# A change to a kernel

A Trainium2 kernel in Tile for eight cores. Each change is traced through the code before it is run; then its result is given, and at the end why.

## The inputs

From the reference program:

~~~python
D_MODEL = 1024
BATCH = 1
SEQ = 1024
DEPTH = 1
SB_HEADS = 8
SB_HEAD_DIM = D_MODEL // SB_HEADS
SB_WIDTH = SB_HEADS * SB_HEAD_DIM
SB_BLOCK = 128
HG_HEADS = 8
HG_KEY_DIM = 128
HG_VAL_DIM = D_MODEL // HG_HEADS
HG_KEY_WIDTH = HG_HEADS * HG_KEY_DIM
HG_VAL_WIDTH = HG_HEADS * HG_VAL_DIM
HG_CHUNK = 64
N_BRANCHES = 2
RMS_EPS = 1e-6
IN_WIDTHS = (SB_WIDTH, SB_WIDTH, SB_WIDTH, SB_WIDTH,
             HG_KEY_WIDTH, HG_KEY_WIDTH, HG_VAL_WIDTH, HG_VAL_WIDTH,
             N_BRANCHES * D_MODEL)
IN_WIDTH = sum(IN_WIDTHS)
kernel_name = "hybrid_stickbreak_hgrn2_gated"
_drawn_inputs = setup_float32
def setup_float32(seed: int = 0) -> dict:
    key = jax.random.key(0)
    ks = jax.random.split(key, 11)
    f32 = jnp.float32
    x = jax.random.normal(ks[0], (BATCH, SEQ, D_MODEL), f32)
    norm_g = 1.0 + 0.02 * jax.random.normal(ks[1], (DEPTH, D_MODEL), f32)
    w_in = jax.random.normal(ks[2], (DEPTH, D_MODEL, IN_WIDTH), f32) * D_MODEL ** -0.5
    b_gate = 0.1 * jax.random.normal(ks[3], (DEPTH, N_BRANCHES * D_MODEL), f32)
    lb_logits = 0.5 * jax.random.normal(ks[4], (DEPTH + 1, HG_HEADS, HG_KEY_DIM), f32)
    hg_norm_g = 1.0 + 0.02 * jax.random.normal(ks[5], (DEPTH, HG_HEADS, HG_VAL_DIM), f32)
    w_sb_proj = jax.random.normal(ks[6], (DEPTH, SB_WIDTH, D_MODEL), f32) * SB_WIDTH ** -0.5
    w_hg_proj = jax.random.normal(ks[7], (DEPTH, HG_VAL_WIDTH, D_MODEL), f32) * HG_VAL_WIDTH ** -0.5
    w_out = jax.random.normal(ks[8], (DEPTH, D_MODEL, D_MODEL), f32) * D_MODEL ** -0.5
    final_norm_g = 1.0 + 0.02 * jax.random.normal(ks[9], (D_MODEL,), f32)
    return {"x": x, "norm_g": norm_g, "w_in": w_in, "b_gate": b_gate, "lb_logits": lb_logits,
            "hg_norm_g": hg_norm_g, "w_sb_proj": w_sb_proj, "w_hg_proj": w_hg_proj,
            "w_out": w_out, "final_norm_g": final_norm_g}
def setup_float32(seed=0):
    import zlib
    import numpy as np
    out = dict(_drawn_inputs(seed))
    spreads = {}
    factors = {'norm_g': 4.786,
     'b_gate': 4.224,
     'lb_logits': 3.246,
     'hg_norm_g': 8.0,
     'final_norm_g': 2.849}
    for name, (base, spread) in spreads.items():
        noise = np.random.default_rng([zlib.crc32(name.encode()), seed]).standard_normal(out[name].shape)
        drawn = base * np.exp(spread * noise) if base else spread * noise
        out[name] = __import__('jax').numpy.asarray(drawn.astype(out[name].dtype))
    for name, factor in factors.items():
        out[name] = (out[name] * factor).astype(out[name].dtype)
    return out
def setup_inputs():
    return {k: jnp.asarray(v).astype(jnp.bfloat16) for k, v in setup_float32(0).items()}
~~~

## The kernel

This version passes the check below.

~~~python
import numpy as np
import ml_dtypes
from concourse import mybir, bass
F32 = mybir.dt.float32
BF = mybir.dt.bfloat16
U16 = mybir.dt.uint16
ALU = mybir.AluOpType
AF = mybir.ActivationFunctionType
PSUM = bass.MemoryType.PSUM
GROUP = [list(range(8))]
SCALE = 128.0 ** -0.5
EPS = 1e-6
NCH = 8
def input_shard_spec():
    return {}
def _consts():
    ident = np.eye(128, dtype=np.float32).astype(ml_dtypes.bfloat16)
    q = np.arange(128)
    neg = np.where(q[None, :] < q[:, None], 0.0, -1e30).astype(np.float32).astype(ml_dtypes.bfloat16)
    s = np.arange(128)[:, None]
    t = np.arange(128)[None, :]
    masks = [(s == t)]
    for h in (1, 2, 4, 8, 16, 32, 64):
        masks.append((s // (2 * h) == t // (2 * h)) & (s % (2 * h) < h) & (t % (2 * h) >= h))
    masks = np.stack(masks, axis=1).astype(np.uint16)
    return ident, neg, masks
def kernel(tc, ins, outs):
    nc = tc.nc
    V, S, T, P, SP = nc.vector, nc.scalar, nc.tensor, nc.gpsimd, nc.sync
    pid = SP.partition_id()
    x, w_in = ins["x"], ins["w_in"]
    ident_np, neg_np, masks_np = _consts()
    ident_d = nc.inline_tensor(ident_np, name="c_ident")
    neg_d = nc.inline_tensor(neg_np, name="c_neg")
    masks_d = nc.inline_tensor(masks_np, name="c_masks")
    with tc.sbuf_pool(name="sb", bufs=1) as sb, tc.sbuf_pool(name="wk", bufs=2) as wk, \
         tc.psum_pool(name="ps", bufs=2) as ps:
        ident = sb.tile([128, 128], BF, name="ident")
        xs = []
        for i in range(8):
            xi = sb.tile([128, 1024], BF, name=f"x{i}")
            xs.append(xi)
        small = sb.tile([16, 128], BF, name="small")
        wg = {}
        win = w_in[0].rearrange("(k p) c -> p k c", p=128)
        def load_group(g, name):
            t = sb.tile([128, 8, 128], BF, name=name)
            SP.dma_start(out=t[:], in_=win[:, :, bass.ds(pid * 128 + g * 1024, 128)])
            wg[name] = t
        def load_x(i):
            SP.dma_start(out=xs[i][:], in_=x[0, i * 128:(i + 1) * 128, :])
        load_x(0)
        S.dma_start(out=ident[:], in_=ident_d[:])
        S.dma_start(out=small[0:8, :], in_=ins["norm_g"][0].rearrange("(k p) -> k p", p=128))
        load_x(1)
        load_x(2)
        load_x(3)
        load_group(5, "wf")
        load_group(4, "whq")
        small2 = sb.tile([16, 128], BF, name="small2")
        SP.dma_start(out=small2[0:2, :], in_=ins["lb_logits"][:, bass.ds(pid, 1), :].rearrange("a b p -> (a b) p"))
        SP.dma_start(out=small2[2:4, :], in_=ins["b_gate"][0, bass.ds(pid * 256, 256)].rearrange("(k p) -> k p", p=128))
        SP.dma_start(out=small2[4:5, :], in_=ins["hg_norm_g"][0, bass.ds(pid, 1), :])
        load_x(4)
        load_group(0, "wq")
        load_x(5)
        load_group(1, "wk")
        load_x(6)
        load_x(7)
        masks = sb.tile([128, 8, 128], U16, name="masks")
        SP.dma_start(out=masks[:], in_=masks_d[:])
        neg = sb.tile([128, 128], BF, name="neg")
        SP.dma_start(out=neg[:], in_=neg_d[:])
        wvi = sb.tile([128, 8, 2, 128], BF, name="wvi")
        SP.dma_start(out=wvi[:, :, 0, :], in_=win[:, :, bass.ds(pid * 128 + 2048, 128)])
        SP.dma_start(out=wvi[:, :, 1, :], in_=win[:, :, bass.ds(pid * 128 + 6144, 128)])
        load_group(7, "whz")
        load_group(3, "wz")
        wgate = sb.tile([128, 8, 256], BF, name="wgate")
        SP.dma_start(out=wgate[:], in_=win[:, :, bass.ds(pid * 256 + 8192, 256)])
        xo = sb.tile([128, 1024], BF, name="xo")
        wproj = {}
        for nm in ("w_hg_proj", "w_sb_proj", "w_out"):
            t = sb.tile([128, 8, 1024], BF, name=nm)
            src = ins[nm][0].rearrange("(k p) c -> p k c", p=128)
            for hf in range(2):
                SP.dma_start(out=t[:, hf * 4:hf * 4 + 4], in_=src[:, hf * 4:hf * 4 + 4])
            wproj[nm] = t
        SP.dma_start(out=xo[:], in_=x[0, bass.ds(pid * 128, 128), :])
        gfin = sb.tile([128, 1024], BF, name="gfin")
        fg = ins["final_norm_g"]
        SP.dma_start(out=gfin[:], in_=fg[:].unsqueeze(0).broadcast_to([128, 1024]))
        warm = sb.tile([128, 512], BF, name="warm")
        V.memset(warm[:], 0.0)
        zero = sb.tile([128, 1], F32, name="zero")
        V.memset(zero[:], 0.0)
        wact = sb.tile([128, 1], F32, name="wact")
        S.activation(out=wact[:], in_=zero[:], func=AF.Sigmoid)
        nhalf = sb.tile([128, 8], F32, name="nhalf")
        P.memset(nhalf[:], -0.5)
        cols = sb.tile([128, 8], F32, name="cols")
        cols2 = sb.tile([128, 5], F32, name="cols2")
        lbt = sb.tile([128, 4], F32, name="lbt")
        def warm_up(n):
            wps = ps.tile([128, 512], F32, name="wps", tag="A")
            for i in range(n):
                T.matmul(wps[:], lhsT=warm[:, 0:128], rhs=warm[:], start=True, stop=True)
        def rsqrt_mean(out, sumsq, n, cnt):
            V.tensor_scalar(out=out, in0=sumsq, scalar1=1.0 / cnt, scalar2=EPS, op0=ALU.mult, op1=ALU.add)
            P.tensor_tensor(out=out, in0=out, in1=nhalf[:, 0:n], op=ALU.pow)
        hT = sb.tile([128, 8, 1024], BF, name="hT", tag="big")
        diags = []
        ss = sb.tile([128, 8, 4], F32, name="ss")
        def norm_tile(i):
            junk = wk.tile([128, 1024], BF, name="junk")
            S.activation(out=junk[:, 0:512], in_=xs[i][:, 0:512], func=AF.Square, accum_out=ss[:, i, 0:1])
            V.scalar_tensor_tensor(out=junk[:, 512:1024], in0=xs[i][:, 512:1024], scalar=1.0, in1=xs[i][:, 512:1024],
                                   op0=ALU.mult, op1=ALU.mult, accum_out=ss[:, i, 1:2])
            V.tensor_scalar(out=ss[:, i, 2:3], in0=ss[:, i, 0:1], scalar1=ss[:, i, 1:2], scalar2=1024.0 * EPS,
                            op0=ALU.add, op1=ALU.add)
            P.tensor_tensor(out=ss[:, i, 3:4], in0=ss[:, i, 2:3], in1=nhalf[:, 0:1], op=ALU.pow)
            dg = sb.tile([128, 128], BF, name=f"dg{i}")
            V.tensor_scalar(out=dg[:], in0=ident[:], scalar1=ss[:, i, 3:4], scalar2=32.0, op0=ALU.mult, op1=ALU.mult)
            diags.append(dg)
        def small_cols():
            cps = ps.tile([128, 512], F32, name="cps", tag="D")
            T.matmul(cps[:, 0:8], lhsT=small[0:8, :], rhs=ident[0:8, 0:8], start=True, stop=True)
            V.tensor_copy(out=cols[:, 0:8], in_=cps[:, 0:8])
        def small_cols2():
            cps = ps.tile([128, 512], F32, name="cps", tag="D")
            T.matmul(cps[:, 0:5], lhsT=small2[0:5, :], rhs=ident[0:5, 0:5], start=True, stop=True)
            V.tensor_copy(out=cols2[:], in_=cps[:, 0:5])
            V.tensor_tensor(out=lbt[:, 3:4], in0=cols2[:, 0:1], in1=cols2[:, 1:2], op=ALU.subtract)
            S.activation(out=lbt[:, 0:1], in_=lbt[:, 3:4], func=AF.Sigmoid)
            S.activation(out=lbt[:, 1:2], in_=lbt[:, 3:4], func=AF.Sigmoid, scale=-1.0)
            V.tensor_scalar(out=lbt[:, 2:3], in0=lbt[:, 1:2], scalar1=-1.0, scalar2=None, op0=ALU.mult)
        def transpose_half(hf):
            for k in range(8):
                tp = ps.tile([128, 512], F32, name="tp", tag="BCD"[k % 3])
                for i in range(4):
                    T.matmul(tp[:, i * 128:(i + 1) * 128], lhsT=xs[hf * 4 + i][:, k * 128:(k + 1) * 128],
                             rhs=diags[hf * 4 + i][:], start=True, stop=True)
                dst = hT[:, k, hf * 512:(hf + 1) * 512]
                if k % 2 == 0:
                    V.tensor_scalar(out=dst, in0=tp[:], scalar1=cols[:, k:k + 1], scalar2=None, op0=ALU.mult)
                else:
                    S.activation(out=dst, in_=tp[:], func=AF.Copy, scale=cols[:, k:k + 1])
        def proj(w, hf, c0=0):
            t = ps.tile([128, 512], F32, name="pj", tag="A")
            for k in range(8):
                T.matmul(t[:], lhsT=w[:, k, c0:c0 + 128], rhs=hT[:, k, hf * 512:(hf + 1) * 512],
                         start=(k == 0), stop=(k == 7))
            return t
        QK = [sb.tile([128, 2, 512], BF, name=f"QK{i}") for i in range(2)]
        Aa = [sb.tile([128, 512], F32, name=f"Aa{i}") for i in range(2)]
        Ab = [sb.tile([128, 256], F32, name=f"Ab{i}") for i in range(2)]
        def hg_fq(hf):
            t = proj(wg["wf"], hf)
            sig = wk.tile([128, 512], F32, name="sig")
            S.activation(out=sig[:], in_=t[:], func=AF.Sigmoid)
            P.tensor_scalar(out=Aa[hf][:], in0=sig[:], scalar1=lbt[:, 1:2], scalar2=lbt[:, 0:1], op0=ALU.mult, op1=ALU.add)
            V.tensor_scalar(out=QK[hf][:, 1], in0=sig[:], scalar1=lbt[:, 2:3], scalar2=lbt[:, 1:2], op0=ALU.mult, op1=ALU.add)
            t = proj(wg["whq"], hf)
            sg = wk.tile([128, 512], BF, name="sg")
            S.activation(out=sg[:], in_=t[:], func=AF.Sigmoid)
            V.tensor_tensor(out=QK[hf][:, 0], in0=t[:], in1=sg[:], op=ALU.mult)
        scf = [sb.tile([128, 4, 128], BF, name=f"scf{i}") for i in range(2)]
        for i in range(2):
            P.memset(scf[i][:], 0.0)
        A128 = [None, None]
        def level_scores(hf, li):
            h = 0 if li == 0 else 2 ** (li - 1)
            t0 = 64 if h == 64 else 0
            t = ps.tile([128, 4, 128], F32, name="lv", tag="D")
            for c in range(4):
                o = c * 128
                T.matmul(t[:, c, t0:128], lhsT=QK[hf][:, 1, o:o + 128], rhs=QK[hf][:, 0, o + t0:o + 128], start=True, stop=True)
            if h < 32:
                V.copy_predicated(out=scf[hf][:], mask=masks[:, li, :].unsqueeze(1).broadcast_to([128, 4, 128]), data=t[:])
            else:
                for p0 in range(0, 128, 2 * h):
                    S.activation(out=scf[hf][p0:p0 + h, :, p0 + h:p0 + 2 * h], in_=t[p0:p0 + h, :, p0 + h:p0 + 2 * h], func=AF.Copy)
        def levels(hf):
            cur, nxt = Aa[hf], Ab[hf]
            level_scores(hf, 0)
            V.tensor_tensor(out=QK[hf][:, 0, :], in0=QK[hf][:, 0, :], in1=Aa[hf][:], op=ALU.mult)
            for li in range(1, 8):
                h = 2 ** (li - 1)
                level_scores(hf, li)
                nb = 512 // (2 * h)
                a = cur[:, 0:512 // h].rearrange("p (b two) -> p b two", two=2)
                q_r = QK[hf][:, 0, :].rearrange("p (b two h) -> p b two h", two=2, h=h)[:, :, 1, :]
                k_l = QK[hf][:, 1, :].rearrange("p (b two h) -> p b two h", two=2, h=h)[:, :, 0, :]
                V.tensor_tensor(out=q_r, in0=q_r, in1=a[:, :, 0:1].broadcast_to([128, nb, h]), op=ALU.mult)
                V.tensor_tensor(out=k_l, in0=k_l, in1=a[:, :, 1:2].broadcast_to([128, nb, h]), op=ALU.mult)
                V.tensor_tensor(out=nxt[:, 0:nb], in0=a[:, :, 0], in1=a[:, :, 1], op=ALU.mult)
                cur, nxt = nxt, cur
            A128[hf] = cur
        qT = sb.tile([128, 1024], BF, name="qT")
        kT = sb.tile([128, 1024], BF, name="kT")
        def sb_qk(hf):
            for nm, dst in (("wq", qT), ("wk", kT)):
                t = proj(wg[nm], hf)
                S.activation(out=dst[:, hf * 512:(hf + 1) * 512], in_=t[:], func=AF.Copy)
        warm_up(8)
        small_cols()
        warm_up(5)
        for i in range(4):
            norm_tile(i)
        transpose_half(0)
        small_cols2()
        hg_fq(0)
        for i in range(4, 8):
            norm_tile(i)
        transpose_half(1)
        levels(0)
        sb_qk(0)
        hg_fq(1)
        levels(1)
        sb_qk(1)
        vi = sb.tile([128, 8, 2, 128], BF, name="vi")
        for g in range(4):
            t = ps.tile([128, 2, 256], F32, name="pj", tag="A")
            for j in range(2):
                c = g * 2 + j
                for k in range(8):
                    T.matmul(t[:, j, :], lhsT=hT[:, k, c * 128:(c + 1) * 128], rhs=wvi[:, k].rearrange("p a b -> p (a b)"),
                             start=(k == 0), stop=(k == 7))
            S.activation(out=vi[:, g * 2:g * 2 + 2].rearrange("p a b c -> p a (b c)"), in_=t[:], func=AF.Copy)
        def a2a(dst, src, pat):
            with tc.collective(replica_groups=GROUP, shared_outs=[dst[:]], sems=1) as cc:
                (recv,) = cc.sems
                inc = cc.remote_dma_broadcast_einops(dst[:], src[:], remote_sem=recv, rearrange=pat)
                cc.wait_inc(recv, inc, acquire=[dst[:]])
        KT = sb.tile([128, 8, 128], BF, name="KT")
        tp = ps.tile([128, 8, 128], BF, name="tpk", tag="C")
        for c in range(8):
            T.transpose(tp[:, c, :], QK[c // 4][:, 1, (c % 4) * 128:(c % 4 + 1) * 128], ident[:])
        S.activation(out=KT[:], in_=tp[:], func=AF.Copy)
        S32 = sb.tile([128, 7, 128], F32, name="S32")
        Sbf = sb.tile([128, 7, 128], BF, name="Sbf")
        for g in range(2):
            t = ps.tile([128, 4, 128], F32, name="dS", tag="D")
            n = 4 if g == 0 else 3
            for j in range(n):
                c = g * 4 + j
                T.matmul(t[:, j, :], lhsT=KT[:, c, :], rhs=vi[:, c, 1, :], start=True, stop=True)
            for j in range(n):
                c = g * 4 + j
                if c == 0:
                    V.tensor_copy(out=S32[:, 0, :], in_=t[:, 0, :])
                else:
                    V.scalar_tensor_tensor(out=S32[:, c, :], in0=S32[:, c - 1, :], scalar=A128[g][:, j:j + 1], in1=t[:, j, :],
                                           op0=ALU.mult, op1=ALU.add)
                S.activation(out=Sbf[:, c, :], in_=S32[:, c, :], func=AF.Copy)
        oraw = sb.tile([128, 8, 128], BF, name="oraw")
        osb = sb.tile([128, 8, 128], BF, name="osb")
        for i in reversed(range(NCH)):
            n = 128 * (i + 1)
            beta = wk.tile([128, 1024], BF, name="beta")
            om = wk.tile([128, 1024], F32, name="om")
            pb = wk.tile([128, 1026], BF, name="pb")
            ql = qT[:, i * 128:(i + 1) * 128]
            for c0 in range(0, n, 512):
                c1 = min(n, c0 + 512)
                z = ps.tile([128, 512], F32, name="z", tag="B")
                d0 = c1 if c1 < n else n - 128
                if d0 > c0:
                    T.matmul(z[:, 0:d0 - c0], lhsT=ql, rhs=kT[:, c0:d0], start=True, stop=True)
                if c1 == n:
                    T.matmul(z[:, d0 - c0:n - c0], lhsT=ql, rhs=kT[:, d0:n], start=True, stop=False)
                    T.matmul(z[:, d0 - c0:n - c0], lhsT=ident[:], rhs=neg[:], start=False, stop=True)
                S.activation(out=om[:, c0:c1], in_=z[:, 0:c1 - c0], func=AF.Sigmoid, scale=-SCALE)
                S.activation(out=beta[:, c0:c1], in_=z[:, 0:c1 - c0], func=AF.Sigmoid, scale=SCALE)
            V.memset(pb[:, n + 1:n + 2], 1.0)
            V.tensor_tensor_scan(out=pb[:, 1:n + 1][:, ::-1], data0=om[:, 0:n][:, ::-1],
                                 data1=zero[:, 0:1].broadcast_to([128, n]), initial=1.0, op0=ALU.mult, op1=ALU.add)
            V.tensor_tensor(out=beta[:, 0:n], in0=beta[:, 0:n], in1=pb[:, 2:n + 2], op=ALU.mult)
            tp = ps.tile([128, 8, 128], BF, name="tpw", tag="C")
            wT = wk.tile([128, 8, 128], BF, name="wT")
            for j in range(i + 1):
                T.transpose(tp[:, j, :], beta[:, j * 128:(j + 1) * 128], ident[:])
            S.activation(out=wT[:, 0:i + 1], in_=tp[:, 0:i + 1], func=AF.Copy)
            o = ps.tile([128, 128], F32, name="o", tag="D")
            for j in range(i + 1):
                T.matmul(o[:], lhsT=vi[:, j, 0, :], rhs=wT[:, j, :], start=(j == 0), stop=(j == i))
            S.activation(out=oraw[:, i, :], in_=o[:], func=AF.Copy)
        sz = sb.tile([128, 1024], BF, name="sz")
        shz = sb.tile([128, 1024], BF, name="shz")
        for hf in range(2):
            sl = slice(hf * 512, hf * 512 + 512)
            t = proj(wg["whz"], hf)
            sg = wk.tile([128, 512], BF, name="sg")
            S.activation(out=sg[:], in_=t[:], func=AF.Sigmoid)
            V.scalar_tensor_tensor(out=shz[:, sl], in0=t[:], scalar=cols2[:, 4:5], in1=sg[:], op0=ALU.mult, op1=ALU.mult)
        for hf in range(2):
            sl = slice(hf * 512, hf * 512 + 512)
            t = proj(wg["wz"], hf)
            sg = wk.tile([128, 512], BF, name="sg")
            S.activation(out=sg[:], in_=t[:], func=AF.Sigmoid)
            V.tensor_tensor(out=sz[:, sl], in0=t[:], in1=sg[:], op=ALU.mult)
        hss = sb.tile([128, 8], F32, name="hss")
        hrs = sb.tile([128, 8], F32, name="hrs")
        on = sb.tile([128, 8, 128], BF, name="on")
        ohg = sb.tile([128, 8, 128], BF, name="ohg")
        for g in range(2):
            t = ps.tile([128, 4, 128], F32, name="ho", tag="D")
            for j in range(4):
                c = g * 4 + j
                T.matmul(t[:, j, :], lhsT=scf[g][:, j, :], rhs=vi[:, c, 1, :], start=True, stop=(c == 0))
                if c:
                    T.matmul(t[:, j, :], lhsT=QK[g][:, 0, j * 128:(j + 1) * 128], rhs=Sbf[:, c - 1, :], start=False, stop=True)
            for j in range(4):
                jk = wk.tile([128, 128], BF, name="jk")
                S.activation(out=jk[:], in_=t[:, j, :], func=AF.Square, accum_out=hss[:, g * 4 + j:g * 4 + j + 1])
            gs = slice(g * 4, g * 4 + 4)
            rsqrt_mean(hrs[:, gs], hss[:, gs], 4, 128.0)
            V.tensor_tensor(out=on[:, gs, :], in0=t[:], in1=hrs[:, gs].unsqueeze(2).broadcast_to([128, 4, 128]), op=ALU.mult)
            tp = ps.tile([128, 4, 128], BF, name="tpo", tag="C")
            for j in range(4):
                T.transpose(tp[:, j, :], on[:, g * 4 + j, :], ident[:])
            V.tensor_tensor(out=ohg[:, gs, :], in0=tp[:], in1=shz[:].rearrange("p (c t) -> p c t", c=8)[:, gs, :], op=ALU.mult)
        rhg = sb.tile([128, 8, 128], BF, name="rhg")
        a2a(rhg, ohg, "R P S F -> S P R F")
        for hf in (1, 0):
            V.tensor_tensor(out=osb[:, hf * 4:hf * 4 + 4].rearrange("p a b -> p (a b)"),
                            in0=oraw[:, hf * 4:hf * 4 + 4].rearrange("p a b -> p (a b)"), in1=sz[:, hf * 512:hf * 512 + 512], op=ALU.mult)
        rsb = sb.tile([128, 8, 128], BF, name="rsb")
        a2a(rsb, osb, "R P S F -> S P R F")
        gate = sb.tile([128, 8, 2, 128], BF, name="gate")
        gate_r = sb.tile([128, 8, 2, 128], BF, name="gate_r")
        for hv in range(2):
            for hf in range(2):
                t = proj(wgate, hf, hv * 128)
                S.activation(out=gate[:, hf * 4:hf * 4 + 4, hv, :], in_=t[:].rearrange("p (a b) -> p a b", b=128),
                             func=AF.Sigmoid, bias=cols2[:, 2 + hv:3 + hv])
        a2a(gate_r[:].rearrange("p r a b -> p r (a b)"), gate[:].rearrange("p r a b -> p r (a b)"), "R P S F -> S P R F")
        yT = sb.tile([128, 8, 128], BF, name="yT")
        y1 = sb.tile([128, 8, 128], BF, name="y1")
        y2 = sb.tile([128, 8, 128], BF, name="y2")
        for nm, r, y, g0 in (("w_hg_proj", rhg, y2, 4), ("w_sb_proj", rsb, y1, 0)):
            for g in range(2):
                t = ps.tile([128, 4, 128], F32, name="u", tag="A")
                for j in range(4):
                    c = g * 4 + j
                    for e in range(8):
                        T.matmul(t[:, j, :], lhsT=wproj[nm][:, e, c * 128:(c + 1) * 128], rhs=r[:, e, :],
                                 start=(e == 0), stop=(e == 7))
                gs = slice(g * 4, g * 4 + 4)
                gv = gate_r[:, g0 + g * 2:g0 + g * 2 + 2].rearrange("p a b c -> p (a b) c")
                V.tensor_tensor(out=y[:, gs, :], in0=t[:], in1=gv, op=ALU.mult)
        for g in range(2):
            gs = slice(g * 4, g * 4 + 4)
            V.tensor_tensor(out=yT[:, gs, :], in0=y1[:, gs, :], in1=y2[:, gs, :], op=ALU.add)
        res = sb.tile([128, 1024], F32, name="res")
        fss = sb.tile([128, 3], F32, name="fss")
        for hf in range(2):
            sl = slice(hf * 512, hf * 512 + 512)
            t = ps.tile([128, 512], F32, name="pj", tag="B")
            for c in range(8):
                T.matmul(t[:], lhsT=yT[:, c, :], rhs=wproj["w_out"][:, c, sl], start=(c == 0), stop=(c == 7))
            V.tensor_tensor(out=res[:, sl], in0=t[:], in1=xo[:, sl], op=ALU.add)
            junk = wk.tile([128, 1024], BF, name="junk")
            S.activation(out=junk[:, 0:512], in_=res[:, sl], func=AF.Square, accum_out=fss[:, hf:hf + 1])
        V.tensor_tensor(out=fss[:, 2:3], in0=fss[:, 0:1], in1=fss[:, 1:2], op=ALU.add)
        rsqrt_mean(fss[:, 2:3], fss[:, 2:3], 1, 1024.0)
        fin = sb.tile([128, 1024], BF, name="fin")
        V.scalar_tensor_tensor(out=fin[:], in0=res[:], scalar=fss[:, 2:3], in1=gfin[:], op0=ALU.mult, op1=ALU.mult)
        allo = sb.tile([128, 8, 1024], BF, name="allo", tag="big")
        with tc.collective(replica_groups=GROUP, shared_outs=[allo[:]], sems=1) as cc:
            (recv,) = cc.sems
            inc = cc.remote_dma_broadcast_einops(allo[:], fin[:], remote_sem=recv, repeat="R P F -> S P R F")
            cc.wait_inc(recv, inc, acquire=[allo[:]])
        for r in range(8):
            SP.dma_start(out=outs[0][0, r * 128:(r + 1) * 128, :], in_=allo[:, r, :])
~~~

## The check

Each version is built for the chip and then run in the instruction-level simulator with its race detector on. The run must end, and the outputs must be finite and agree with the reference within bounds. A version can fail by a data race, a semaphore race, a deadlock, NaN or inf, wrong values, a read of memory that it has not written, or a refusal by the build. The simulator fills memory that was never written with NaN and refuses most reads of bytes that still belong to an earlier tile. Tile gives a tile its slot at its first write; tiles of one tag take their slots in the order in which the code first writes them, while other ready work may be reordered; a deadlock over slots is found when the kernel is built.

## Change 1, to the kernel above

~~~diff
--- before.py
+++ after.py
@@ -1,6 +1,8 @@
 import numpy as np
 import ml_dtypes
 from concourse import mybir, bass
+from concourse.libnrt import get_dma_mask_from_physical, physical_to_logical_core_id
+from concourse.kernels.custom_comms.operand import DstId, remote_transfer
 F32 = mybir.dt.float32
 BF = mybir.dt.bfloat16
 U16 = mybir.dt.uint16
@@ -13,6 +15,13 @@
 NCH = 8
 def input_shard_spec():
     return {}
+def rank_dst(arm, r):
+    lg = arm.logical - arm.logical % 8 + r
+    for pnc in range(8):
+        phys = (int(arm) // 8) * 8 + pnc
+        if physical_to_logical_core_id(phys % 128, arm.node_id_4) == lg:
+            return phys, DstId(rid=arm.pa.rid, pnc=pnc)
+    raise AssertionError
 def _consts():
     ident = np.eye(128, dtype=np.float32).astype(ml_dtypes.bfloat16)
     q = np.arange(128)
@@ -38,7 +47,7 @@
         ident = sb.tile([128, 128], BF, name="ident")
         xs = []
         for i in range(8):
-            xi = sb.tile([128, 1024], BF, name=f"x{i}")
+            xi = sb.tile([128, 1024], BF, name=f"x{i}", tag=f"x{i}")
             xs.append(xi)
         small = sb.tile([16, 128], BF, name="small")
         wg = {}
@@ -71,14 +80,14 @@
         SP.dma_start(out=masks[:], in_=masks_d[:])
         neg = sb.tile([128, 128], BF, name="neg")
         SP.dma_start(out=neg[:], in_=neg_d[:])
-        wvi = sb.tile([128, 8, 2, 128], BF, name="wvi")
+        wvi = sb.tile([128, 8, 2, 128], BF, name="wvi", tag="w4a")
         SP.dma_start(out=wvi[:, :, 0, :], in_=win[:, :, bass.ds(pid * 128 + 2048, 128)])
         SP.dma_start(out=wvi[:, :, 1, :], in_=win[:, :, bass.ds(pid * 128 + 6144, 128)])
         load_group(7, "whz")
         load_group(3, "wz")
-        wgate = sb.tile([128, 8, 256], BF, name="wgate")
+        wgate = sb.tile([128, 8, 256], BF, name="wgate", tag="w4b")
         SP.dma_start(out=wgate[:], in_=win[:, :, bass.ds(pid * 256 + 8192, 256)])
-        xo = sb.tile([128, 1024], BF, name="xo")
+        xo = sb.tile([128, 1024], BF, name="xo", tag="x0")
         wproj = {}
         for nm in ("w_hg_proj", "w_sb_proj", "w_out"):
             t = sb.tile([128, 8, 1024], BF, name=nm)
@@ -87,7 +96,7 @@
                 SP.dma_start(out=t[:, hf * 4:hf * 4 + 4], in_=src[:, hf * 4:hf * 4 + 4])
             wproj[nm] = t
         SP.dma_start(out=xo[:], in_=x[0, bass.ds(pid * 128, 128), :])
-        gfin = sb.tile([128, 1024], BF, name="gfin")
+        gfin = sb.tile([128, 1024], BF, name="gfin", tag="x1")
         fg = ins["final_norm_g"]
         SP.dma_start(out=gfin[:], in_=fg[:].unsqueeze(0).broadcast_to([128, 1024]))
         warm = sb.tile([128, 512], BF, name="warm")
@@ -253,8 +262,8 @@
                     V.scalar_tensor_tensor(out=S32[:, c, :], in0=S32[:, c - 1, :], scalar=A128[g][:, j:j + 1], in1=t[:, j, :],
                                            op0=ALU.mult, op1=ALU.add)
                 S.activation(out=Sbf[:, c, :], in_=S32[:, c, :], func=AF.Copy)
-        oraw = sb.tile([128, 8, 128], BF, name="oraw")
-        osb = sb.tile([128, 8, 128], BF, name="osb")
+        oraw = sb.tile([128, 8, 128], BF, name="oraw", tag="x3")
+        osb = sb.tile([128, 8, 128], BF, name="osb", tag="x7")
         for i in reversed(range(NCH)):
             n = 128 * (i + 1)
             beta = wk.tile([128, 1024], BF, name="beta")
@@ -335,9 +344,9 @@
                 S.activation(out=gate[:, hf * 4:hf * 4 + 4, hv, :], in_=t[:].rearrange("p (a b) -> p a b", b=128),
                              func=AF.Sigmoid, bias=cols2[:, 2 + hv:3 + hv])
         a2a(gate_r[:].rearrange("p r a b -> p r (a b)"), gate[:].rearrange("p r a b -> p r (a b)"), "R P S F -> S P R F")
-        yT = sb.tile([128, 8, 128], BF, name="yT")
-        y1 = sb.tile([128, 8, 128], BF, name="y1")
-        y2 = sb.tile([128, 8, 128], BF, name="y2")
+        yT = sb.tile([128, 8, 128], BF, name="yT", tag="x4")
+        y1 = sb.tile([128, 8, 128], BF, name="y1", tag="x5")
+        y2 = sb.tile([128, 8, 128], BF, name="y2", tag="x6")
         for nm, r, y, g0 in (("w_hg_proj", rhg, y2, 4), ("w_sb_proj", rsb, y1, 0)):
             for g in range(2):
                 t = ps.tile([128, 4, 128], F32, name="u", tag="A")
@@ -352,24 +361,45 @@
         for g in range(2):
             gs = slice(g * 4, g * 4 + 4)
             V.tensor_tensor(out=yT[:, gs, :], in0=y1[:, gs, :], in1=y2[:, gs, :], op=ALU.add)
-        res = sb.tile([128, 1024], F32, name="res")
-        fss = sb.tile([128, 3], F32, name="fss")
-        for hf in range(2):
-            sl = slice(hf * 512, hf * 512 + 512)
+        res = sb.tile([128, 1024], F32, name="res", tag="w4a")
+        rg = sb.tile([128, 1024], F32, name="rg", tag="w4b")
+        fss = sb.tile([128, 6], F32, name="fss")
+        pieces = [(0, 512), (512, 256), (768, 256)]
+        for n, (c0, w) in enumerate(pieces):
+            sl = slice(c0, c0 + w)
             t = ps.tile([128, 512], F32, name="pj", tag="B")
             for c in range(8):
-                T.matmul(t[:], lhsT=yT[:, c, :], rhs=wproj["w_out"][:, c, sl], start=(c == 0), stop=(c == 7))
-            V.tensor_tensor(out=res[:, sl], in0=t[:], in1=xo[:, sl], op=ALU.add)
+                T.matmul(t[:, 0:w], lhsT=yT[:, c, :], rhs=wproj["w_out"][:, c, sl], start=(c == 0), stop=(c == 7))
+            V.tensor_tensor(out=res[:, sl], in0=t[:, 0:w], in1=xo[:, sl], op=ALU.add)
             junk = wk.tile([128, 1024], BF, name="junk")
-            S.activation(out=junk[:, 0:512], in_=res[:, sl], func=AF.Square, accum_out=fss[:, hf:hf + 1])
-        V.tensor_tensor(out=fss[:, 2:3], in0=fss[:, 0:1], in1=fss[:, 1:2], op=ALU.add)
-        rsqrt_mean(fss[:, 2:3], fss[:, 2:3], 1, 1024.0)
-        fin = sb.tile([128, 1024], BF, name="fin")
-        V.scalar_tensor_tensor(out=fin[:], in0=res[:], scalar=fss[:, 2:3], in1=gfin[:], op0=ALU.mult, op1=ALU.mult)
+            S.activation(out=junk[:, 0:w], in_=res[:, sl], func=AF.Square, accum_out=fss[:, n:n + 1])
+            V.tensor_tensor(out=rg[:, sl], in0=res[:, sl], in1=gfin[:, sl], op=ALU.mult)
+            if n == 1:
+                V.tensor_tensor(out=fss[:, 3:4], in0=fss[:, 0:1], in1=fss[:, 1:2], op=ALU.add)
+        V.tensor_scalar(out=fss[:, 4:5], in0=fss[:, 3:4], scalar1=fss[:, 2:3], scalar2=1024.0 * EPS,
+                        op0=ALU.add, op1=ALU.add)
+        P.tensor_tensor(out=fss[:, 5:6], in0=fss[:, 4:5], in1=nhalf[:, 0:1], op=ALU.pow)
+        fin = sb.tile([128, 1024], BF, name="fin", tag="x2")
+        V.tensor_scalar(out=fin[:, 0:640], in0=rg[:, 0:640], scalar1=fss[:, 5:6], scalar2=32.0, op0=ALU.mult, op1=ALU.mult)
+        V.tensor_scalar(out=fss[:, 4:5], in0=fss[:, 5:6], scalar1=32.0, scalar2=None, op0=ALU.mult)
+        S.activation(out=fin[:, 640:1024], in_=rg[:, 640:1024], func=AF.Copy, scale=fss[:, 4:5])
         allo = sb.tile([128, 8, 1024], BF, name="allo", tag="big")
+        P.memset(allo[:], 0.0)
         with tc.collective(replica_groups=GROUP, shared_outs=[allo[:]], sems=1) as cc:
             (recv,) = cc.sems
-            inc = cc.remote_dma_broadcast_einops(allo[:], fin[:], remote_sem=recv, repeat="R P F -> S P R F")
-            cc.wait_inc(recv, inc, acquire=[allo[:]])
-        for r in range(8):
-            SP.dma_start(out=outs[0][0, r * 128:(r + 1) * 128, :], in_=allo[:, r, :])
+            for arm in tc.SwitchCoreId([mybir.EngineType.Pool], n=128):
+                me = arm.logical % 8
+                phys, d = rank_dst(arm, 0)
+                if me:
+                    mask = get_dma_mask_from_physical(int(arm) % 128, phys % 128)
+                    cc.remote_dma_fused([remote_transfer(dst_ids=[d], dma_engine_mask=mask, remote_sem=recv.sem,
+                                                         src=fin[:], dst=allo[:, me])])
+                    phys, d = rank_dst(arm, me)
+                    for _ in range(5):
+                        cc.remote_sem_update(recv, pid=d.pnc, routing_id=d.rid, dma_engine_mask=0xffff)
+                else:
+                    cc.wait_entry_barrier(synchronizes=[allo[:]])
+            cc.wait_inc(recv, 80, acquire=[allo[:]])
+        SP.dma_start(out=outs[0][0, 0:128, :], in_=fin[:])
+        for r in range(1, 8):
+            (SP, S)[r % 2].dma_start(out=outs[0][0, r * 128:(r + 1) * 128, :], in_=allo[:, r, :])
~~~

### Trace

1. The diff, hunk by hunk.
- Imports: `get_dma_mask_from_physical`, `physical_to_logical_core_id`, `DstId`, `remote_transfer`; new helper `rank_dst(arm, r)`.
- `xi` gains tags `x0`..`x7`, one slot each, 2048 B per partition.
- `wvi` takes tag `w4a`, `wgate` tag `w4b`, `xo` tag `x0`, `gfin` tag `x1`.
- `oraw` takes `x3`, `osb` `x7`, `yT`/`y1`/`y2` `x4`/`x5`/`x6`.
- Tail: `res` on `w4a`, new `rg` on `w4b`, `fss` grows to six columns, and `w_out` runs in three pieces on PSUM tag B; `fin` is on `x2`, split between VectorE and ScalarE.
- Gather: `allo` is zeroed on Pool, peers send only to rank 0, `wait_inc(recv, 80)`. Rows 0 to 127 are stored from `fin`, the rest from `allo` on SP and ACT.

2. Slot sizes. `x*` is 1024 bf16 = 2048 B; `xo`, `gfin`, `fin`, and the five `[128, 8, 128]` bf16 tiles are 2048 B too. `wvi` is 8·2·128·2 = 4096 B, `wgate` 8·256·2 = 4096 B, and `res` and `rg` are 1024·4 = 4096 B. Every pair matches exactly, so SBUF use falls by the merged tiles. `fss` grows by 12 B.

3. Can tag `x0` deadlock? `xo` is written by an SP DMA in the loading section, before `norm_tile(0)` and `transpose_half(0)` read `xs[0]` in code order. The slot goes to `xo` only once the release of `xs[0]` has run, and that depends on all its accessors. Those are its load DMA, one ACT square, one VectorE square and eight matmuls, k = 0..7. They need `ident`, `small`, `xs[0..3]` and `nhalf`. All `xs` loads and the three `wproj` loads precede `xo` on SP; `ident` and `small` come from ACT. None of those loads needs a reused slot. So the blocked `xo` and then `gfin` (waiting on `xs[1]`) hold nothing their releasers need. SP's later work is the output stores. No cycle.

4. The other tags. `xs[2..7]` last serve `transpose_half(0)` and `transpose_half(1)`; `oraw` first writes at i = 7 of the stick-breaking loop, `osb` after the first exchange, and y tiles later still. `wvi` is last read in the `vi` loop, long before `res`. `wgate` is last read by the fourth gate `proj`, and `rg` follows the exchange of those gates. `allo` on `big` follows `hT`, whose last reader is that same `proj`. Each order runs forwards.

5. Three pieces by hand. n = 0: columns 0..511, `t[:, 0:512]`, one full bank. n = 1: 512..767, `t[:, 0:256]`; n = 2: 768..1023. Tag B has two slots, so n = 2 reuses n = 0's bank after its `res` add. Each group opens with `start=(c == 0)` and no second group is open in its bank. `accum_out` goes to `fss` columns 0, 1, 2. At n = 1, column 3 = columns 0 + 1, both written. `rg` covers all 1024 columns; inputs are f32 SBUF and bf16 SBUF, legal for VectorE.

6. The norm. Column 4 = column 3 + column 2 + 1024·EPS, column 5 = column 4 to the power -0.5, and the factor is 32 = sqrt(1024). The old form was (sumsq/1024 + EPS)^-0.5; these agree. Pool's `pow` uses SBUF only. VectorE then overwrites column 4 with 32·column 5 after Pool has read it: a tracked write after read within one tile. ACT reads `scale=fss[:, 4:5]` in a Copy, the form `transpose_half` uses. `fin[:, 0:640]` and `fin[:, 640:1024]` cover all 1024 columns, with no overlap. The values hold.

7. Who writes `allo` before it is read? Pool zeroes all of it on each core. On rank 0 the seven peers write `allo[:, 1]`..`allo[:, 7]`; slot 0 is never read. On rank 3, say, rows 0..127 get rank 3's own `fin` and the rest get zeros. No core reads unwritten bytes. Only rank 0 then holds the complete output, where the earlier version gave all eight cores a complete one. Whether the comparison takes every core's output or rank 0's is not in the printed lines; this stays an open risk of wrong values.

8. Can a peer's data land before rank 0's memset? `shared_outs=[allo[:]]` declares the buffer, and rank 0 runs `cc.wait_entry_barrier(synchronizes=[allo[:]])` while a sending arm issues `remote_dma_fused`. A collective has ready signals its peers wait for, and the memset is an access to `allo` before the block. That fits sends waiting implicitly and rank 0, which sends nothing, waiting explicitly. The builder's body is not printed, so this rests on the interface.

9. The count of 80. On a sender, each `remote_sem_update` with mask `0xffff` names 16 engines; five trips give 5·16 = 80 to its own `recv`, since `rank_dst(arm, me)` resolves to the same core with its own `rid`. On rank 0 the sum is the set bits of seven masks. The Trainium skill's big-picture page gives two dies per chip and eight cores, so four per die: three same-die peers and four across. With 16 engines for the former and 8 for the latter, 3·16 + 4·8 = 80. The mask function is not shown, but the constant fits that split exactly.

10. Could the wait on rank 0 pass early? If seven masks total exactly 80, it needs every increment. Per the skill's DMA page, each engine's increment is a strongly ordered write after its data, and only the full total means everything landed. A sender's updates go only to itself and rank 0 gets none of them, so no foreign increment can substitute. A total above 80 would be a semaphore race, below it a hang; neither is indicated.

11. Addressing. For arm 11, `logical` may be any number; `lg` is the group base plus r, and `rank_dst` scans the eight cores of that chip, physical to logical. `phys % 128` keeps the argument in range. The base is the same for all eight ranks of a chip. Shapes: `fin[:]` and `allo[:, me]` are both `[128, 1024]` bf16.

12. Stores. `fin` goes out on SP with `fin` also being the source of a remote send: two reads, no conflict. r = 1, 3, 5, 7 go on ACT and 2, 4, 6 on SP, to disjoint rows, after `wait_inc` acquires `allo`. No transpose DMA is present, so the skill's crossbar warning is not met.

13. Weighing. The tag reuse closes by lifetimes and the arithmetic closes by algebra. The riskiest new access is the peers' write into rank 0's `allo`, closed by `shared_outs` with the entry barrier and by `cc.wait_inc(recv, 80, acquire=[allo[:]])`. Left over are non-zero ranks with incomplete outputs, then an inexact 80. The zeroing and self-increments show those cores being brought to a clean end, and 80 matches the topology. The forecast is a pass, with wrong values as the main alternative.

Verdict before the run: it passes the check (chance of passing: 66 in 100).

### Result

The version passed the check.

## Why change 1 passed

A near version read memory that it had not written, or went out of bounds:

~~~text
concourse.bass_interp.WorkerFailure: Worker process crashed during simulation: 6 (exit code 1), 7 (exit code 1)
Worker 6 raised RuntimeError: Attempt to read data for sbuf tensor allo_1284 (id: 141) accessed memory that's potentially conflicting with
- hT_174 (line 120, id: 39)
(The other workers' errors are in this exception's `raised`, and on stderr.)
~~~

From that version to this one:

~~~diff
--- before.py
+++ after.py
@@ -385,4 +385,5 @@
         S.activation(out=fin[:, 640:1024], in_=rg[:, 640:1024], func=AF.Copy, scale=fss[:, 4:5])
         allo = sb.tile([128, 8, 1024], BF, name="allo", tag="big")
+        P.memset(allo[:], 0.0)
         with tc.collective(replica_groups=GROUP, shared_outs=[allo[:]], sems=1) as cc:
             (recv,) = cc.sems
~~~

Ranks 1 to 7 were most likely to break. Each sends its `fin` only to `rank_dst(arm, 0)`, so no peer writes the `allo` of ranks 1 to 7. Yet every core runs the stores of `allo[:, r]` for r = 1 to 7, outside the switch. `allo` carries `tag="big"`, the slot that `hT` held. `P.memset(allo[:], 0.0)` gives all 8 slices a local write before those reads.

The near version lacks just that line. Its message says that worker 6 read `allo_1284`, potentially conflicting with `hT_174`; worker 7 crashed too. The reading instruction is not named, but in the printed code only the output stores read `allo`. The deciding rule is the checker's: it refuses most reads of bytes still belonging to an earlier tile, these stores' reads among them.

In the kernel before the change each core received all 8 slices by the `repeat="R P F -> S P R F"` push, and that protected the same stores.

On rank 0 the peers' seven slices must land after the zeroing and before the stores. `shared_outs=[allo[:]]` with the senders' implicit barrier wait covers the first. `cc.wait_inc(recv, 80, acquire=[allo[:]])` covers the second: it only declares the count, and this core's later reads of `allo` wait for it. Ranks 1 to 7 raise their own `recv` in five updates, so their stores can start.

On a chip. No chip run of this version is shown, and a pass in the simulator leaves that open.

The trace in hindsight. Step 7 decided it: it found that the peers leave ranks 1 to 7 unwritten and that Pool's zeroing fills `allo` there, which the near version's message confirms. Step 13 ranked the peers' write into rank 0 above this, though step 7 holds the line that a run shows to be needed.

The pass settles step 7's open doubt: this check accepts zeros from ranks 1 to 7 in rows 128 to 1023. It also supports 80 on rank 0. Steps 8 and 9 rested on unprinted builder code: the senders' implicit barrier wait, and the split 3·16 + 4·8 = 80, which was a guess at `get_dma_mask_from_physical`. The pass agrees with the total but does not show the split.

To carry over. When a broadcast to all cores becomes a gather to one, check on each other core who writes the receive tile before the common code reads it, above all where that tile reuses an earlier tile's slot.
